# A change to a kernel

A Trainium2 kernel in raw Bass. Each change is traced through the code before it is run; then its result is given, and at the end why.

## The inputs

From the reference program:

~~~python
D_MODEL = 1024
BATCH = 1
SEQ = 512
DEPTH = 2
CHUNK = 64
EPS = 1e-6
HEAD_DIM = 64
H_A = D_MODEL // (2 * HEAD_DIM)
A_PREV_CHUNKS = 8
MAX_REL_DIST = 256
H_B = D_MODEL // (2 * HEAD_DIM)
H_B_KV = H_B // 4
B_WINDOW = 128
B_PREV_CHUNKS = B_WINDOW // CHUNK
ATTN_PROJ = 3 * H_A * HEAD_DIM + H_B * HEAD_DIM + 2 * H_B_KV * HEAD_DIM
D_INNER = 2 * D_MODEL
SSM_HEAD_DIM = 64
SSM_HEADS = D_INNER // SSM_HEAD_DIM
SSM_GROUPS = 4
SSM_STATE = 128
SSM_CONV = 4
SSD_CHUNK = 64
SSM_CONV_CH = D_INNER + 2 * SSM_GROUPS * SSM_STATE
SSM_PROJ = D_INNER + SSM_CONV_CH + SSM_HEADS
D_FF = ((8 * D_MODEL // 3 + 127) // 128) * 128
FFN_CONV = 3
N_A_LAYERS = DEPTH // 2
N_B_LAYERS = DEPTH - N_A_LAYERS
CONV_WIDTH = 31
DIFF_HEADS = 8
DIFF_HEAD_DIM = 64
DIFF_V_DIM = 2 * DIFF_HEAD_DIM
ROT_DIM = DIFF_HEAD_DIM // 4
ROPE_THETA = 500000.0
Q_BLOCK = 128
MEM_TOKENS = 256
MEM_HEADS = 4
MEM_HEAD_DIM = D_MODEL // MEM_HEADS
FFN_HIDDEN = -(-(8 * D_MODEL) // (3 * 256)) * 256
def setup_inputs(seed=0):
    out = dict(first_inputs(seed))
    for name, value in second_inputs(seed + 1).items():
        if name != "x":
            out[name + "_2"] = value
    return out
def setup_inputs(seed=0):
    import zlib
    import numpy as np
    out = dict(_drawn_inputs(seed))
    spreads = {}
    factors = {'q_norm_a': 7.153,
     'k_norm_a': 7.672,
     'q_norm_b': 5.0,
     'k_norm_b': 4.255,
     'ffn_conv_b': 3.245,
     'norm_mix_2': 5.823,
     'norm_mem_2': 8.0,
     'norm_ffn_2': 4.509,
     'norm_final_2': 25.63,
     'conv_b_pw1_2': 8.0,
     'conv_b_dw_2': 4.812,
     'conv_ln_g_2': 4.957,
     'conv_ln_b_2': 8.0,
     'conv_b_pw2_2': 5.491,
     'kv_norm_2': 6.828,
     'diff_lambda_q1_2': 3.634,
     'diff_lambda_k1_2': 7.067,
     'diff_lambda_k2_2': 7.846,
     'diff_subln_g_2': 170.124,
     'sinks': 64.0}
    for name, (base, spread) in spreads.items():
        noise = np.random.default_rng([zlib.crc32(name.encode()), seed]).standard_normal(out[name].shape)
        drawn = base * np.exp(spread * noise) if base else spread * noise
        out[name] = __import__('jax').numpy.asarray(drawn.astype(out[name].dtype))
    for name, factor in factors.items():
        out[name] = (out[name] * factor).astype(out[name].dtype)
    return out
~~~

## The kernel

This version passes the check below. Parts that the changes do not touch are left out, as marked.

~~~python
import math
from contextlib import ExitStack
import numpy as np
import concourse.bass as bass
from concourse import mybir
F32 = mybir.dt.float32
F32R = mybir.dt.float32r
BF16 = mybir.dt.bfloat16
I32 = mybir.dt.int32
ALU = mybir.AluOpType
ACT = mybir.ActivationFunctionType
AX_X = mybir.AxisListType.X
ds = bass.ds
P = 128
S = 512
D = 1024
KD = D // P
# ... lines 18 to 25 left out
M = 256
# ... lines 27 to 31 left out
BANKS = 4
# ... lines 33 to 35 left out
RING = 4
PROBS = 4
# ... lines 38 to 60 left out
NCST = sum(n for _, n in CONSTS)
# ... lines 62 to 69 left out
        self.slab0, self.chunk0 = slab0, chunk0
# ... lines 71 to 78 left out
        st = Stream(name, chunks, kc, slab, chunk)
# ... lines 80 to 104 left out
ALL = ("attn", "ffn0", "ssm", "ffn1", "conf", "mem0", "glu0", "diff", "mem1", "glu1", "final")
OF = {"attn": ("attn_in", "attn_out0", "attn_out1"), "ffn0": ("ffn_in0", "ffn_out0"), "ssm": ("ssm_in", "ssm_out"),
      "ffn1": ("ffn_in1", "ffn_out1"), "conf": ("pw1", "mem_k0", "mem_v0", "pw2"), "mem0": ("mem_q0", "mem_out0"),
      "glu0": ("glu_in0", "glu_out0"), "diff": ("diff_in", "mem_kv1", "diff_out"),
      "mem1": ("mem_q1", "mem_out1"), "glu1": ("glu_in1", "glu_out1"), "final": ()}
GAIN = {"attn": "norm_mix0", "ffn0": "norm_ffn0", "ssm": "norm_mix1", "ffn1": "norm_ffn1", "conf": "norm_mix2_0",
        "mem0": "norm_mem2_0", "glu0": "norm_ffn2_0", "diff": "kv_norm", "mem1": "norm_mem2_1",
        "glu1": "norm_ffn2_1", "final": "norm_final"}
def build(nc, A, out, stages=ALL):
# ... lines 114 to 116 left out
    with ExitStack() as ctx:
        sems = {}
        def sem(name):
            if name not in sems:
                sems[name] = ctx.enter_context(nc.semaphore(name))
            return sems[name]
        base = (nc.sbuf_base + 63) // 64 * 64
        cursor = [base]
        def sb(name, shape, dt=F32):
            t = nc.alloc_sbuf_tensor_at(name, list(shape), dt, offset=cursor[0])
            n = int(np.prod(shape[1:])) * (2 if dt == BF16 else 4)
            cursor[0] += (n + 31) // 32 * 32
            assert cursor[0] <= nc.sbuf_usable_end, (name, cursor[0] - nc.sbuf_usable_end)
            return t
# ... lines 131 to 178 left out
        rel_t = sb("rel_t", [P, 8, 640])
# ... lines 180 to 182 left out
        cst = sb("cst", [P, NCST])
# ... lines 184 to 186 left out
        m_v = sb("m_v", [P, M // P, D])
        behind_m = cursor[0]
        cursor[0] = a_common
        d_q = sb("d_q", [P, KD, S])
        cursor[0] = behind_m
        d_k = sb("d_k", [P, RING, S])
# ... lines 193 to 199 stand in the diff
        lam_e = sb("lam_e", [P, 4])
        o_r = sb("o_r", [P, NT * KD])
# ... lines 202 to 242 left out
        bank = [ctx.enter_context(nc.psum_tensor(f"bank{i}", [P, 512], F32)) for i in range(8)]
# ... lines 244 to 248 left out
        w_landed = [sem(f"w_landed{i}") for i in range(SLOTS)]
        w_split = sem("w_split")
        w_half = sem("w_half")
        w_used = sem("w_used")
        bank_free = sem("bank_free")
        const_first, const_in = sem("const_first"), sem("const_in")
        x_in = [sem(f"x_in{c}") for c in range(KD)]
        init_done = sem("init_done")
        x_sq, x_hi, x_lo, x_acc = (sem(n) for n in ("x_sq", "x_hi", "x_lo", "x_acc"))
        acc_zero = sem("acc_zero")
        nrm_sum, nrm_root, nrm_ready = (sem(n) for n in ("nrm_sum", "nrm_root", "nrm_ready"))
        dve_step = sem("dve_step")
        f_tap, f_conv, f_silu, f_prod, f_hi, f_lo = (sem(n) for n in ("f_tap", "f_conv", "f_silu", "f_prod", "f_hi", "f_lo"))
        out_ready, out_done = sem("out_ready"), sem("out_done")
        q_sq, q_sum, q_root, q_rec, q_bc, q_ready = (
            sem(n) for n in ("q_sq", "q_sum", "q_root", "q_rec", "q_bc", "q_ready"))
        b_score, b_max, b_exp, b_sink, b_turn, b_copied, b_pv, b_rec, b_otok, b_ot, b_oh, b_ol = (
            sem(n) for n in ("b_score", "b_max", "b_exp", "b_sink", "b_turn", "b_copied", "b_pv", "b_rec", "b_otok", "b_ot",
                             "b_oh", "b_ol"))
        v_turned, v_ready = sem("v_turned"), sem("v_ready")
        a_score, a_max, a_exp, a_prob, a_turn, a_pt, a_pv, a_oh, a_ol = (
            sem(n) for n in ("a_score", "a_max", "a_exp", "a_prob", "a_turn", "a_pt", "a_pv", "a_oh", "a_ol"))
        cst_in, cst_ready, sink_in, sink_ready, rel_done = (
            sem(n) for n in ("cst_in", "cst_ready", "sink_in", "sink_ready", "rel_done"))
        rel_in = [sem(f"rel_in{h}") for h in range(8)]
# ... lines 274 to 326 left out
        def released(k):
# ... lines 328 to 332 left out
            if kind == "values":
                return v_ready, 2 + VALUES.index(n) + 1
# ... lines 335 to 349 left out
        def mem_units():
            units, groups = [], []
            for h in range(KD // 2):
                first = len(units)
                for t in range(NT):
                    scores = [(m_q[:, 2 * h + k, t * P:(t + 1) * P], m_k[:, 2 * h + k, :], 0, M) for k in range(2)]
                    u = Unit(scores, M, 0.0625)
                    u.pv = [(m_v[:, kt, (2 * h + d) * P:(2 * h + d + 1) * P], kt, 2 * h + d, 0, P, t)
# ... lines 358 to 362 left out
        def diff_units():
            units, groups = [], []
            for h in range(KD):
                first = len(units)
                for t in range(NT):
                    nk = P * (t + 1)
                    for comp in range(2):
                        lo, hi = 64 * comp, 64 * comp + 64
                        u = Unit([(d_q[lo:hi, h, t * P:(t + 1) * P], d_k[lo:hi, h % RING, 0:nk], 0, nk),
                                  (ident_b[:], masks_b[:, 1, :], nk - P, P)], nk, 0.125)
                        u.pv = [(d_v[:, h % RING, kt * P:(kt + 1) * P], kt, h, 0, P, t) for kt in range(t + 1)]
# ... lines 374 to 376 left out
        UNITS["diff"] = diff_units()
# ... lines 378 to 395 left out
        m_landed, m_half, m_split = sem("m_landed"), sem("m_half"), sem("m_split")
        r_rot, r_t, r_c, r_done = sem("r_rot"), sem("r_t"), sem("r_c"), sem("r_done")
# ... lines 398 to 403 stand in the diff
            sem(n) for n in ("c_gate", "c_sig", "c_dia", "c_pe", "c_step", "c_done", "c_out"))
        c_msum, c_mrow, c_cent, c_csq, c_vsum, c_rec, c_norm, c_silu = (
            sem(n) for n in ("c_msum", "c_mrow", "c_cent", "c_csq", "c_vsum", "c_rec", "c_norm", "c_silu"))
        s_padded, s_tap, s_conv, s_v, s_e, s_e0, s_tp, s_tokd, s_eld = (
            sem(n) for n in ("s_padded", "s_tap", "s_conv", "s_v", "s_e", "s_e0", "s_tp", "s_tokd", "s_eld"))
        s_made, s_taken, s_xw_d, s_xd_d, s_scaled = (sem(n) for n in ("s_made", "s_taken", "s_xw_d", "s_xd_d", "s_scaled"))
        s_bc, s_exp, s_mask, s_dec, s_cp, s_m, s_y, s_yb, s_yz, s_sq, s_sum, s_root, s_rec, s_dia, s_spread, s_yn = (
            sem(n) for n in ("s_bc", "s_exp", "s_mask", "s_dec", "s_cp", "s_m", "s_y", "s_yb", "s_yz", "s_sq", "s_sum",
                             "s_root", "s_rec", "s_dia", "s_spread", "s_yn"))
        s_added = sem("s_added")
        s_yh, s_yl, s_zd, s_split, s_low = (sem(n) for n in ("s_yh", "s_yl", "s_zd", "s_split", "s_low"))
        block = ctx.enter_context(nc.Block())
        @block.sync
        def _(sp):
            def load_stream(st):
                w = A["w_" + st.name]
                def turn(i, chunks):
                    for j in range(chunks):
                        for t in range(st.per):
# ... lines 423 to 426 left out
                            src = w[ds(4 * i + j, 1), :, ks] if not isinstance(i, int) \
                                else w[4 * i + j:4 * i + j + 1, :, ks]
                            sp.dma_start(w_raw[:, slot, 0:st.width], src.rearrange("a p n -> (a p) n")) \
# ... lines 430 to 438 left out
        def _(pool):
# ... lines 440 to 444 left out
            pool.affine_select(out=ident[:], in_=ident[:], compare_op=ALU.not_equal, fill=1.0, base=0,
# ... lines 446 to 451 left out
            def attn_stream(st):
                for c in range(st.chunks):
                    if 3 <= c < 11:
                        pool.dma_start(rel_t[:, c - 3, :], A["rel_t"][c - 3]).then_inc(rel_in[c - 3], 16)
                    if 6 <= c < 14:
# ... lines 457 to 460 left out
                        pool.tensor_scalar(rel_t[:, h, :], rel_t[:, h, :], 8.0, None, ALU.mult).then_inc(rel_done, 1)
                        pool.wait_ge(rel_done, 2 * h + 1)
                        pool.tensor_tensor(rel_t[:, h, S:], rel_t[:, h, S:], masks_b[:, 0, :], ALU.add).then_inc(rel_done, 1)
# ... lines 464 to 525 left out
            def ssm_scan():
                for n in range(KI):
# ... lines 528 to 531 left out
                    for g, r in late_items(n):
                        if r == 3:
                            ssm_inputs(g)
                        elif r == 5:
                            ssm_values(g)
                        elif r >= 7:
# ... lines 538 to 545 left out
        def _(pe):
# ... lines 547 to 549 left out
            def gemm(st, hi, lo, n, ready, after=None, peel=0, tail=0, start=0, stop=None, after_i=None):
                def chunk(c, j, i):
                    b = bank[(st.chunk0 + j) % BANKS][:, 0:n]
                    pe.wait_ge(bank_free, st.chunk0 + c + 1)
                    k = 0
                    for t, nb in enumerate(st.slabs):
                        slot = (st.slab0 + j * st.per + t) % SLOTS
                        pe.wait_ge(w_split, SLOTS + st.slab0 + c * st.per + t + 1)
                        for q in range(nb):
# ... lines 559 to 564 left out
                            pe.matmul(b, wh, lo[:, k, 0:n], start=False, stop=False)
# ... lines 566 to 577 left out
            def v_turn(src, v, new, n, bnk):
                pe.wait_ge(bank_free, new)
                pe.wait_ge(v_ready, v + 1)
                for t in range(n // P):
                    mm = pe.transpose(bnk[:, t * P:(t + 1) * P], src[:, t * P:(t + 1) * P], ident[:])
                mm.then_inc(v_turned, 1)
            def attention(units, groups, peers=1, out=None):
# ... lines 585 to 604 left out
                def turn(m):
                    u = units[peers * (m + 1) - 1]
                    src = a_prob_t[:, peers * m % PROBS, :]
# ... lines 608 to 614 left out
                def outputs(m):
# ... lines 616 to 622 left out
                    for v, kt, ch, lo, hi, t in u.pv:
                        mm = pe.matmul(bank[5 + ch % 2][lo:hi, t * P:(t + 1) * P], v,
# ... lines 625 to 645 left out
            def attn():
                st, first, wo = ST["attn_in"], ST["attn_out0"], ST["attn_out1"]
                x0 = KD * nrm[0]
                def projections():
                    for c in range(18):
# ... lines 651 to 653 left out
                        pe.wait_ge(bank_free, BANKS + place - 1)
# ... lines 655 to 665 left out
                    for c in range(KD):
# ... lines 667 to 669 left out
                        pe.wait_ge(bank_free, BANKS + place - 1)
# ... lines 671 to 682 left out
                def feed(n):
                    for _ in range(n):
                        next(work, None)
# ... lines 686 to 694 left out
                def values(c):
                    pe.wait_ge(bank_free, BANKS + st.chunk0 + c + 1)
# ... lines 697 to 710 left out
                def score(m):
# ... lines 712 to 717 left out
                    for half in range(2):
                        lo, hi = 64 * half, 64 * half + 64
                        q = b_q[lo:hi, pair - 4 if is_rel(m) else 4 + pair, t * P:(t + 1) * P]
                        k = b_k[lo:hi, pair - 4 if is_rel(m) else 4, k0:k0 + nk]
# ... lines 722 to 732 left out
                def outputs(m):
                    pair, t = m // NT, m % NT
                    k0, nk = keys_of(m)
                    if t == 0:
                        pe.wait_ge(v_ready, 2 + 1 + max(pair - 3, 0))
# ... lines 738 to 740 left out
                    for half in range(2):
# ... lines 742 to 744 left out
                        for kt in range(nk // P):
                            v0 = k0 + kt * P + 64 * half
                            mm = pe.matmul(bank[6][:, o:o + 64], b_pt[:, u % 4, kt * P:(kt + 1) * P], b_v[:, vs, v0:v0 + 64],
                                           start=(kt == 0), stop=(kt == nk // P - 1), skip_group_check=True)
                    mm.then_inc(b_pv, 1)
                for x in range(SLOT0):
                    feed(EARLY[x])
# ... lines 752 to 755 left out
                for m in range(BM + 2):
                    if m < BM:
                        score(m)
                    for f in range(3):
                        x = SLOT0 + 3 * m + f
                        feed(attn_fed(x) - attn_fed(x - 1))
# ... lines 762 to 770 left out
            def mem(l):
                gemm(ST[f"mem_q{l}"], xh, xl, S, x_ready(KD * nrm[0]), first_sum, peel=4)
                keep_clock(6)
                pe.wait_ge(bank_free, BANKS + ST[f"mem_q{l}"].chunk0 + KD)
                pe.wait_ge(v_ready, 2 + vt[0])
# ... lines 776 to 778 left out
            def diff():
                st, kv, wo = ST["diff_in"], ST["mem_kv1"], ST["diff_out"]
                units, _ = UNITS["diff"]
                x0 = KD * nrm[0]
                u0, t0, g0, v0 = au[0], at[0], ag[0], vt[0]
                def chunk(st, c, hi, lo, n, ready):
# ... lines 785 to 787 left out
                    pe.wait_ge(bank_free, BANKS + place - 1)
                    pe.wait_ge(w_split, SLOTS + st.slab0 + c + 1)
                    for k in range(KD):
# ... lines 791 to 794 left out
                        pe.matmul(b, wh, lo[:, k, 0:n], start=False, stop=False)
# ... lines 796 to 812 left out
                    for c in range(KD, 2 * KD):
                        yield from chunk(kv, c, m_hi, m_lo, M, lambda k: None)
                work = projections()
# ... lines 816 to 832 stand in the diff
                def score(m):
                    if m % NT == 0:
                        pe.wait_ge(r_done, 2 + 2 * (m // NT + 1))
# ... lines 836 to 844 left out
                def turn(m):
                    src = a_prob_t[:, 2 * m % PROBS, :]
# ... lines 847 to 849 left out
                    for kt in range(m % NT + 1):
                        mm = pe.transpose(bank[4][:, kt * P:(kt + 1) * P], src[:, kt * P:(kt + 1) * P], ident[:])
                    mm.then_inc(a_turn, 1)
                def outputs(m):
                    h = m // NT
                    if m % NT == 0:
                        pe.wait_ge(v_ready, 2 + v0 + h + 1)
# ... lines 857 to 875 left out
                def turn_memory(c):
                    v = v0 + c
                    if c == KD:
                        pe.wait_ge(o_raw, KD)
                    pe.wait_ge(bank_free, BANKS + kv.chunk0 + c + 1)
                    pe.wait_ge(v_ready, v + 1)
                    src = d_turn[:, c % 2 * M:(c % 2 + 1) * M]
                    for t in range(M // P):
                        mm = pe.transpose(bank[5 + c % 2][:, t * P:(t + 1) * P], src[:, t * P:(t + 1) * P], ident[:])
                    mm.then_inc(v_turned, 1)
# ... lines 886 to 896 stand in the diff
                    if m < DM:
                        score(m)
# ... lines 899 to 911 stand in the diff
                        out(s - 2)
                    feed(n)
                feed(8 * 4 * KD)
                work = memory_values()
                for c in range(KD, 2 * KD):
                    feed(8)
# ... lines 918 to 930 left out
                pe.wait_ge(bank_free, BANKS + wo.chunk0)
                gemm(wo, oh, ol, S, lambda k: pe.wait_ge(a_ol, g0 + k + 1))
            def conf():
                st, mk, mv = ST["pw1"], ST["mem_k0"], ST["mem_v0"]
                x0, g0 = KD * nrm[0], ag[0]
                def chunk(st, c, hi, lo, n, ready):
                    place = st.chunk0 + c
                    b = bank[place % BANKS][:, 0:n]
# ... lines 939 to 941 left out
                    for k in range(KD):
# ... lines 943 to 946 left out
                        pe.matmul(b, wh, lo[:, k, 0:n], start=False, stop=False)
# ... lines 948 to 951 left out
                def values(half):
                    pe.wait_ge(bank_free, mv.chunk0 + 2 * half + 2)
                    for pair in range(KD // 2):
                        o = mv.slab0 + 4 * half + pair
                        pe.wait_ge(w_split, SLOTS + o + 1)
                        for t in range(M // P):
                            b = bank[(mv.chunk0 + 2 * half + t) % BANKS]
# ... lines 959 to 976 left out
                def feed(n):
                    for _ in range(n):
                        next(work, None)
# ... lines 980 to 982 left out
                def conv(p):
                    pe.wait_ge(bank_free, BANKS + st.chunk0 + 2 * p + 2)
# ... lines 985 to 1004 left out
                for p in range(1, KD):
# ... lines 1006 to 1011 left out
                    elif p == KD - 2:
                        feed(KD)
                mean(KD - 3)
                feed(6 * KD)
                mean(KD - 2)
                feed(2 * KD)
                mean(KD - 1)
                for c in range(KD):
                    feed(1)
# ... lines 1021 to 1023 left out
                feed(2 * KD)
                gemm(ST["pw2"], oh, ol, S, lambda k: pe.wait_ge(a_ol, g0 + k + 1))
                ag[0] += KD
            def ssm():
                st = ST["ssm_in"]
                of = lambda t: slice(t * P, (t + 1) * P)
                def item(g, r):
# ... lines 1031 to 1034 left out
                    if r < 4 or r == 5:
                        src = s_xbc[:, 8 + 4 * g + r] if r < 4 else s_xbc[:, g]
                        for t in range(NT):
                            mm = pe.transpose(b[:, of(t)], src[:, of(t)], ident[:])
                    elif r == 4:
# ... lines 1040 to 1047 left out
                def after(c, j):
# ... lines 1049 to 1051 left out
                    if c == 29:
                        pe.wait_ge(s_v, 1)
                        for n, src in enumerate((s_dt[:, 0, :], s_acs, s_dt[:, 1, :])):
                            for t in range(NT):
                                pe.transpose(bank[4][:, (NT * n + t) * SSMH:(NT * n + t + 1) * SSMH], src[:, of(t)],
# ... lines 1057 to 1059 left out
                    if c == 26:
                        pe.wait_ge(bank_free, BANKS + st.chunk0 + 24)
# ... lines 1062 to 1085 left out
                def heads_out(f):
# ... lines 1087 to 1094 left out
                    for t in range(NT):
                        for half in range(2):
                            k, lo = 2 * f + half, 64 * half
                            h = slice(k % 8 * 64, k % 8 * 64 + 64)
                            mm = pe.matmul(y[lo:lo + 64, of(t)], s_xt[g % 2][:, t, h], s_dk[:, k % 4, of(t)],
                                           start=True, stop=(t == 0), skip_group_check=True)
                        for half in range(2 if t else 0):
                            k, lo = 2 * f + half, 64 * half
                            h = slice(k % 8 * 64, k % 8 * 64 + 64)
                            mm = pe.matmul(y[lo:lo + 64, of(t)], s_st[g % 2][:, t - 1, h], s_ea[:, k % 4, of(t)],
# ... lines 1105 to 1125 left out
                pe.wait_ge(bank_free, BANKS + st.chunk0 + st.chunks)
# ... lines 1127 to 1143 left out
            def x_ready(base):
                return lambda k: pe.wait_ge(x_lo, base + k + 1)
# ... lines 1146 to 1158 left out
            for s in stages:
                if s == "attn":
                    attn()
                elif s.startswith("mem"):
                    mem(int(s[3]))
                elif s == "diff":
                    diff()
                elif s == "conf":
                    conf()
                elif s == "ssm":
                    ssm()
                elif s.startswith("ffn"):
                    ffn("ffn_in" + s[3], "ffn_out" + s[3])
                elif s.startswith("glu"):
                    ffn("glu_in" + s[3], "glu_out" + s[3])
                elif s == "final":
                    norm_sum()
        @block.vector
        def _(dve):
# ... lines 1178 to 1199 left out
            def residual(st, gain, bias=None):
                zero_acc()
                k0 = KD * nrm[0]
                def chunk(c, j, i):
                    b = bank[(st.chunk0 + j) % BANKS]
# ... lines 1205 to 1209 left out
                    dve.wait_ge(bank_free, BANKS + st.chunk0 + c + 1)
# ... lines 1211 to 1217 left out
            def attention(units, groups, peers=1, out=None, lam=None):
# ... lines 1219 to 1222 left out
                for s_ in range(U + 6):
# ... lines 1224 to 1239 left out
                    if 0 <= r < U:
# ... lines 1241 to 1248 left out
                        elif r % 2 == 0:
                            step(dve.tensor_scalar(pr, pr, a_stat[:, 4, cs], None, ALU.mult))
                        else:
                            step(dve.tensor_scalar(a_stat[:, 4, cs], a_stat[:, 4, cs], lam, None, ALU.mult))
# ... lines 1253 to 1266 left out
            def mem(l, s):
                q = ST[f"mem_q{l}"]
                norm_recip()
                def query(c, j, i):
                    dve.wait_ge(w_used, SLOTS + q.slab0 + c + 1)
                    dve.tensor_tensor(row(m_q, c), bank[(q.chunk0 + j) % BANKS][:], rstd[:], ALU.mult)\
                        .then_inc(bank_free, 1)
                each(dve, KD, query)
                attention(*UNITS["mem"])
                residual(ST[f"mem_out{l}"], new_x(nxt[s]))
            def diff(s):
                st, kv = ST["diff_in"], ST["mem_kv1"]
                units, _ = UNITS["diff"]
                u0, t0, g0, v0 = au[0], at[0], ag[0], vt[0]
                lam = lam_e[:, 3:4]
                c_rope = acc[:]
                two_pi = 2.0 * math.pi
                c1 = 6.28125
                c2 = float(np.float32(np.round((two_pi - c1) * 2 ** 21) / 2 ** 21))
                c3 = float(np.float32(two_pi - c1 - c2))
# ... lines 1287 to 1293 stand in the diff
                    step(dve.tensor_scalar(turns, turns, magic, None, ALU.subtract))
                    for part in (c1, c2, c3):
                        step(dve.scalar_tensor_tensor(ang, turns, -part, ang, ALU.mult, ALU.add))
                    dve.tensor_scalar(ang, ang, 3.1415925, -3.1415925, ALU.min, ALU.max).then_inc(tab_red, 1)
                def tables():
                    dve.wait_ge(tab_sin, 2)
                    step(dve.tensor_tensor(turns, turns, turns, ALU.mult))
                    dve.tensor_scalar(cosine[:], turns, -2.0, 1.0, ALU.mult, ALU.add).then_inc(tab_done, 1)
# ... lines 1302 to 1309 left out
                def evict(c):
                    if c < 3 * KD:
# ... lines 1312 to 1314 left out
                        if c % 3 == 2:
                            if h:
                                dve.wait_ge(v_turned, v0 + h)
                            dst = d_turn
                        else:
                            dst = d_q[:, h, :] if c % 3 else d_k[:, h % RING, :]
# ... lines 1321 to 1327 left out
                    else:
                        dve.wait_ge(v_turned, v0 + c if c == KD else v0 + c - 1)
# ... lines 1330 to 1332 left out
                    while done[0] < min(diff_fed(m, f) // KD, 4 * KD):
                        evict(done[0])
                        done[0] += 1
# ... lines 1336 to 1344 stand in the diff
                    dve.tensor_tensor(dst, dst, c_rope, ALU.add).then_inc(r_done, 1)
                def peak(m):
                    for n in (2 * m, 2 * m + 1):
# ... lines 1348 to 1352 left out
                def weigh(m):
# ... lines 1354 to 1362 left out
                    step(dve.tensor_scalar(a_stat[:, 4, nx], a_stat[:, 4, nx], lam, None, ALU.mult))
                    dve.scalar_tensor_tensor(first, second, a_stat[:, 4, nx], first, ALU.mult, ALU.add)\
                        .then_inc(a_prob, 1)
                def raw(g):
                    dve.wait_ge(a_pv, t0 + NT * (g + 1))
                    dve.tensor_copy(d_q[:, g, :], bank[5][:]).then_inc(o_raw, 1)
# ... lines 1369 to 1374 left out
                def normed(g):
                    dve.wait_ge(o_bc, g + 1)
                    dve.scalar_tensor_tensor(d_q[:, g, :], d_q[:, g, :], col("subln"), bank[4 + 3 * (g % 2)][:],
                                             ALU.mult, ALU.mult).then_inc(o_new, 1)
                def lower(g):
# ... lines 1380 to 1385 stand in the diff
                    dve.scalar_tensor_tensor(ol[:, c, :], xt[:, c, :], col("norm_mix2_1", c),
                                             oh[:, c, :].bitcast(F32), ALU.mult, ALU.subtract).then_inc(y_lo, 1)
                angles()
                norm_recip()
                evict(0)
                tables()
                evict(1)
                rope(0, 0)
                evict(2)
                rope(0, 1)
                done[0] = 3
# ... lines 1397 to 1431 left out
            def ssm(s):
# ... lines 1433 to 1435 left out
                def steps_in():
                    dve.wait_ge(w_used, SLOTS + st.slab0 + SSM_FIRST)
                    dve.wait_ge(bank_free, BANKS + st.chunk0 + SSM_FIRST - 1)
                    dve.tensor_tensor(t(0), bank[(st.chunk0 + SSM_FIRST - 1) % BANKS][0:32, :], rstd[0:32, :], ALU.mult)\
                        .then_inc(bank_free, 1)
                    dve.wait_ge(bank_free, BANKS + st.chunk0 + SSM_FIRST)
# ... lines 1442 to 1466 left out
                def halves():
# ... lines 1468 to 1470 left out
                    for lo in (32, 96):
                        dve.tensor_tensor(s_pair[lo:lo + 32, :], s_acs, s_pair[0:32, :].bitcast(F32), ALU.subtract)\
# ... lines 1473 to 1480 left out
                def taps(c, j, i):
                    b = bank[(st.chunk0 + j) % BANKS]
# ... lines 1483 to 1491 left out
                def gate(c, j, i):
# ... lines 1493 to 1495 left out
                    dve.tensor_tensor(row(s_z, c - SSM_FIRST), bank[(st.chunk0 + j) % BANKS][:], rstd[:], ALU.mult)\
# ... lines 1497 to 1565 left out
            def conf(s):
# ... lines 1567 to 1571 left out
                def gated(p):
                    a, g = bank[(st.chunk0 + 2 * p) % BANKS], bank[(st.chunk0 + 2 * p + 1) % BANKS]
# ... lines 1574 to 1577 left out
                def entered(p):
                    dve.wait_ge(c_sig, p + 1)
                    dve.wait_ge(bank_free, BANKS + st.chunk0 + 2 * p + 1)
# ... lines 1581 to 1583 left out
                    dve.scalar_tensor_tensor(c_u[:, p % 4, CONVW - 1:], c_a[:, p % 2, :], col("pw1_b", 2 * p),
                                             bank[(st.chunk0 + 2 * p + 1) % BANKS][:], ALU.add, ALU.mult).then_inc(bank_free, 1)
                taken = [0]
                at_tap = {}
                def tap(p, n):
                    if n == 0:
                        dve.wait_ge(c_pe, p + 1)
                        dve.wait_ge(bank_free, BANKS + st.chunk0 + 2 * p + 2)
# ... lines 1592 to 1602 left out
                def key(c):
                    dve.wait_ge(w_used, SLOTS + mk.slab0 + c + 1)
                    dve.tensor_copy(m_k[:, c, :], bank[(mk.chunk0 + c) % BANKS][:, 0:M]).then_inc(bank_free, 1)
# ... lines 1606 to 1652 left out
            def attn(s):
# ... lines 1654 to 1695 left out
                def peak(m):
# ... lines 1697 to 1699 left out
                    for half in range(2):
                        u = 2 * m + half
                        b = step_bank(m, half)[:, 0:nk]
                        if is_rel(m):
# ... lines 1704 to 1706 left out
                            bias, floor = rel_t[:, h, S - P * t:S - P * t + nk], -3.0e38
# ... lines 1708 to 1743 left out
            def ffn(si, so, s, conv):
# ... lines 1745 to 1750 left out
                def pairs(i, jj):
                    p = i * 2 + jj
                    bg, bu = bank[(st.chunk0 + 2 * jj) % BANKS], bank[(st.chunk0 + 2 * jj + 1) % BANKS]
# ... lines 1754 to 1764 left out
                    dve.wait_ge(bank_free, BANKS + st.chunk0 + 2 * p + 2)
# ... lines 1766 to 1776 left out
            dve.sem_inc(bank_free, BANKS)
            dve.sem_inc(w_split, SLOTS)
            dve.sem_inc(w_used, SLOTS)
            dve.sem_inc(v_ready, 2)
# ... lines 1781 to 1790 left out
            if set(stages) & {"attn", "diff", "ssm"}:
                dve.wait_ge(cst_in, 16)
                dve.tensor_copy(masks_b[:], cst[:, 0:3 * P].rearrange("p (a n) -> p a n", a=3)).then_inc(cst_ready, 1)
                dve.tensor_copy(pick[:], cst[:, 3 * P:3 * P + 64]).then_inc(cst_ready, 1)
                dve.tensor_copy(heads[:].rearrange("p (a n) -> p a n", n=64),
                                ident[0:32, 0:8].unsqueeze(2).broadcast_to([32, 8, 64])).then_inc(cst_ready, 1)
                dve.tensor_copy(alibi_b[:], cst[:, 3 * P + 64:].rearrange("p (a n) -> p a n", a=8)).then_inc(cst_ready, 1)
                dve.wait_ge(cst_ready, 5)
            nconv = 0
            for s in stages:
                if s == "attn":
                    attn(s)
                elif s.startswith("mem"):
                    mem(int(s[3]), s)
                elif s == "diff":
                    diff(s)
                elif s == "conf":
                    conf(s)
                elif s == "ssm":
                    ssm(s)
                elif s.startswith("ffn"):
                    ffn("ffn_in" + s[3], "ffn_out" + s[3], s, ("ffn_w" + s[3], "ffn_b" + s[3], nconv))
                    nconv += 1
                elif s.startswith("glu"):
                    ffn("glu_in" + s[3], "glu_out" + s[3], s, None)
                elif s == "final":
# ... lines 1817 to 1821 left out
        def _(act):
# ... lines 1823 to 1845 left out
            def residual(st, gain):
                k0 = KD * nrm[0]
                def chunk(c, j, i):
                    next_half(st, j, i)
                    act.wait_ge(bank_free, BANKS + st.chunk0 + c + 1)
# ... lines 1851 to 1896 left out
            a_aux = sem("a_aux")
# ... lines 1898 to 1904 left out
            def diff(s):
                st, kv = ST["diff_in"], ST["mem_kv1"]
                units, _ = UNITS["diff"]
                u0, t0, g0, v0 = au[0], at[0], ag[0], vt[0]
# ... lines 1909 to 1915 stand in the diff
                    o = st.slab0 + turned[0]
                    half(o, o % SLOTS, o // SLOTS + 1)
                    turned[0] += 1
# ... lines 1919 to 1924 stand in the diff
                def powers(m):
                    for n in (2 * m, 2 * m + 1):
# ... lines 1927 to 1939 left out
                def square(g):
# ... lines 1941 to 1943 left out
                    act.activation(sq[:, 0, :], d_q[:, g, :], ACT.Square).then_inc(o_sq, 1)
                def memory_value(c):
                    act.wait_ge(v_turned, v0 + c + 1)
                    act.activation(m_v[:, :, ds((c - KD) * P, P)],
                                   bank[5 + c % 2][:, 0:M].rearrange("p (a n) -> p a n", n=P), ACT.Copy)\
                        .then_inc(v_ready, 1)
                def upper(g):
                    act.wait_ge(o_new, g + 1)
                    act.activation(oh[:, g, :], d_q[:, g, :], ACT.Copy, scale=1.0 - LAMBDA_INIT)\
# ... lines 1953 to 1957 left out
                next_slab()
                norm_root()
# ... lines 1960 to 1967 stand in the diff
                        powers(m)
                    slabs_fed(m, 1)
# ... lines 1970 to 1972 left out
                        value(h)
                    slabs_fed(m, 2)
# ... lines 1975 to 1980 stand in the diff
                for c in range(KD, 2 * KD):
                    next_slab()
# ... lines 1983 to 1999 left out
            def ssm(s):
# ... lines 2001 to 2005 left out
                def taps(c, j, i):
                    b = bank[(st.chunk0 + j) % BANKS]
# ... lines 2008 to 2013 left out
                def decay_sums():
# ... lines 2015 to 2019 left out
                    for lo in (0, 64):
                        act.activation(s_pair[lo:lo + 32, :], s_acs, ACT.Copy).then_inc(s_split, 1)
                    for lo in range(0, P, 32):
                        act.activation(s_one[lo:lo + 32, :], ident[lo:lo + 32, lo:lo + 32], ACT.Copy).then_inc(s_split, 1)
                def gate(c, j, i):
# ... lines 2025 to 2029 left out
                    act.wait_ge(bank_free, BANKS + st.chunk0 + c + 1)
# ... lines 2031 to 2039 left out
                def taken(g, r):
# ... lines 2041 to 2047 left out
                    src = bank[5][:]
                    if r < 4:
                        dst, src = s_xt[g % 2][:, :, r * P:(r + 1) * P], src.rearrange("p (a n) -> p a n", n=P)
                    else:
                        dst = {4: s_cb[g % 2][:], 5: s_xbc[:, g, :], 6: s_st[g % 2][:, 0, :]}[r]
                    act.activation(dst, src, ACT.Copy).then_inc(s_taken, 1)
# ... lines 2054 to 2094 left out
            def conf(s):
# ... lines 2096 to 2108 left out
                def gate(p):
                    act.wait_ge(c_gate, p + 1)
                    b = bank[(st.chunk0 + 2 * p + 1) % BANKS]
# ... lines 2112 to 2165 left out
            def attn(s):
# ... lines 2167 to 2172 left out
                def square(c):
                    n = NORMED.index(c)
                    g, i = place_of(c)
                    act.wait_ge(bank_free, BANKS + st.chunk0 + c + 1)
# ... lines 2177 to 2187 left out
                def value(c):
                    act.wait_ge(v_turned, VALUES.index(c) + 1)
                    act.activation(b_v[:, value_slot(c), :], bank[7][:], ACT.Copy).then_inc(v_ready, 1)
# ... lines 2191 to 2253 left out
            def ffn(si, so, s, conv):
                norm_root()
                if s == "ffn1":
                    act.dma_start(m_in[:], A["memt"]).then_inc(m_landed, 16)
                f0 = ffns[0]
                ffns[0] += KF
                with act.Fori(0, KF // 2) as i:
                    for jj in range(2):
                        p = i * 2 + jj
                        next_half(ST[si], 2 * jj, i)
                        act.wait_ge(bank_free, BANKS + ST[si].chunk0 + 2 * p + 1)
# ... lines 2265 to 2280 left out
            if set(stages) & {"attn", "diff", "ssm"}:
                act.dma_start(cst[:], A["cst"]).then_inc(cst_in, 16)
            if "attn" in stages:
                act.dma_start(sink_c[:], A["sinks"].rearrange("(a n) -> a n", a=1).broadcast_to([P, 8]))\
# ... lines 2285 to 2292 left out
            for s in stages:
                if s == "attn":
                    attn(s)
                elif s.startswith("mem"):
                    mem(int(s[3]), s)
                elif s == "diff":
                    diff(s)
                elif s == "conf":
                    conf(s)
                elif s == "ssm":
                    ssm(s)
                elif s.startswith("ffn"):
                    ffn("ffn_in" + s[3], "ffn_out" + s[3], s, ("ffn_w" + s[3], "ffn_b" + s[3], k))
                    k += 1
                elif s.startswith("glu"):
                    ffn("glu_in" + s[3], "glu_out" + s[3], s, None)
                elif s == "final":
# ... lines 2310 to 2314 left out
def pack(w):
    k, n = w.shape
    if k % (SLAB * P) and k > SLAB * P:
        w = np.concatenate([w, np.zeros((-k % (SLAB * P), n), w.dtype)], 0)
# ... lines 2319 to 2322 left out
    return np.ascontiguousarray(w.reshape(k // (4 * P), 4, P, n // S, S).transpose(3, 0, 2, 1, 4)).reshape(-1, P, 4 * S)
def fcol(v):
    return np.ascontiguousarray(np.asarray(v).reshape(-1, P).T)
# ... lines 2326 to 2332 stand in the diff
    causal = np.where(m > p, MASKED, 0.0)
    decay = np.where(m < p, MASKED, 0.0)
    heads = (p // 64 + 30 == np.arange(64)[None, :]) * 1.0
    m = np.arange(256)[None, :]
    gone = ((p < 64) & (m >= 192)) | ((p >= 64) & (m < 64))
    alibi = [np.where(gone, MASKED, -8.0 * 2.0 ** -(h + 1) * np.abs(p - m + P)) for h in range(8)]
# ... lines 2339 to 2351 stand in the diff
    parts = [kb, qb[:, 0:P], vb, qb[:, P:]]
    for pair in range(4):
        cs = slice(pair * P, (pair + 1) * P)
        parts += [qa[:, cs], ka[:, cs], va[:, cs]]
    return np.concatenate(parts, 1)
def layout(I):
    A = {}
    A["cst"] = constants()
    reach = np.maximum(np.arange(640)[None, :] - np.arange(P)[:, None] - 256, 0)
    A["rel_t"] = np.ascontiguousarray(np.asarray(I["relpos_table"])[0][:, ::-1][:, reach])
    A["sinks"] = np.ascontiguousarray(np.asarray(I["sinks"][0]).reshape(2, 4).T.reshape(-1))
# ... lines 2363 to 2367 left out
    A["memt"] = np.ascontiguousarray(np.asarray(I["mem_2"])[0].T.reshape(KD, P, M).transpose(1, 0, 2))
# ... lines 2369 to 2375 left out
    A["w_diff_in"] = pack(np.concatenate([heads(I["w_k_shared_2"]), heads(I["diff_w_q_2"][0]),
                                          heads(I["w_v_shared_2"])], 2).reshape(D, 3 * D))
    A["w_diff_out"] = pack(I["diff_w_o_2"][0])
# ... lines 2379 to 2385 stand in the diff
    A["w_ssm_in"] = pack(np.concatenate([bc, xs, dt, np.zeros((D, P - SSMH), np.float32), z], 1))
    A["w_ssm_out"] = pack(I["ssm_w_out"][0])
# ... lines 2388 to 2393 left out
    on_heads = lambda v: np.concatenate([v, np.zeros(P - SSMH, np.float32)])[:, None]
# ... lines 2395 to 2420 left out
    full = np.zeros((P, NCOL), np.float32)
# ... lines 2422 to 2429 left out
    A = layout({name: np.asarray(value) for name, value in inputs.items()})
# ... lines 2431 to 2437 left out
~~~

## The check

Each version is built for the chip and then run in the instruction-level simulator with its race detector on. The run must end, and the outputs must be finite and agree with the reference within bounds. A version can fail by a data race, a semaphore race, a deadlock, NaN or inf, wrong values, a read of memory that it has not written, or a refusal by the build. The simulator fills memory that was never written with NaN and refuses most reads of bytes that still belong to an earlier tile.

## Change 1, to the kernel above

~~~diff
--- before.py
+++ after.py
@@ -193,7 +193,7 @@
         d_v = sb("d_v", [P, RING, S])
         cosine = sb("cosine", [P, S])
         sine = sb("sine", [P, S])
-        rot = sb("rot", [P, P])
+        d_rot = m_v[:, 0, 0:S]
         freq = sb("freq", [P, 1])
         lam_v = d_q[:, 0, 0:256].rearrange("p (a n) -> p a n", a=4)
         lam_t = d_q[:, 1, 0:128].rearrange("p (a n) -> p a n", a=2)
@@ -398,6 +398,7 @@
         y_hi, y_lo = sem("y_hi"), sem("y_lo")
         tab_in, tab_pos, tab_red, tab_sin, tab_done = (sem(n) for n in ("tab_in", "tab_pos", "tab_red", "tab_sin", "tab_done"))
         lam_in, lam_sum, lam_exp = sem("lam_in"), sem("lam_sum"), sem("lam_exp")
+        r_clear = sem("r_clear")
         o_dia, o_bc = sem("o_dia"), sem("o_bc")
         o_raw, o_sq, o_sum, o_root, o_new = (sem(n) for n in ("o_raw", "o_sq", "o_sum", "o_root", "o_new"))
         c_gate, c_sig, c_dia, c_pe, c_step, c_done, c_out = (
@@ -816,17 +817,10 @@
                 def feed(n):
                     for _ in range(n):
                         next(work, None)
-                def turn_rope(h, query):
-                    pe.wait_ge(bank_free, BANKS + st.chunk0 + 3 * h + query + 1)
-                    if query:
-                        pe.wait_ge(r_t, 2 * h + 1)
-                    elif h:
-                        pe.wait_ge(v_ready, 2 + v0 + h)
-                    src = d_q[:, h, :] if query else d_k[:, h % RING, :]
-                    pe.matmul(bank[6][:], rot[:], src, start=True, stop=True).then_inc(r_rot, 1)
                 def turn_value(h):
                     pe.wait_ge(bank_free, BANKS + st.chunk0 + 3 * h + 3)
-                    pe.wait_ge(r_t, 2 * h + 2)
+                    if h:
+                        pe.wait_ge(v_ready, 2 + v0 + h)
                     for t in range(NT):
                         mm = pe.transpose(bank[6][:, t * P:(t + 1) * P], d_turn[:, t * P:(t + 1) * P], ident[:])
                     mm.then_inc(v_turned, 1)
@@ -886,11 +880,7 @@
                 feed(8)
                 norm_sum()
                 feed(12)
-                pe.wait_ge(tab_done, 1)
-                turn_rope(0, 0)
-                feed(6)
-                turn_rope(0, 1)
-                feed(2)
+                feed(8)
                 for m in range(DM + 2):
                     i, s = m % NT, m // NT + 1
                     n = diff_fed(m, 1) - diff_fed(m, 0)
@@ -899,13 +889,9 @@
                     feed(n)
                     if i == 0 and s <= KD:
                         turn_value(s - 1)
-                    if i == 1 and s < KD:
-                        turn_rope(s, 0)
                     if 1 <= m <= DM:
                         turn(m - 1)
                     feed(n)
-                    if i == 2 and s < KD:
-                        turn_rope(s, 1)
                     if m >= 2:
                         outputs(m - 2)
                     if i == 3 and 2 <= s <= KD:
@@ -1287,7 +1273,7 @@
                 magic = 1.5 * 2 ** 23
                 ang, turns = d_t[:, 0, :], d_t[:, 1, :]
                 def angles():
-                    dve.wait_ge(tab_in, 48)
+                    dve.wait_ge(tab_in, 32)
                     step(dve.tensor_copy(ang, pos_i))
                     step(dve.tensor_scalar(ang, ang, freq[:, 0:1], None, ALU.mult))
                     step(dve.tensor_scalar(turns, ang, 1.0 / two_pi, magic, ALU.mult, ALU.add))
@@ -1336,9 +1322,9 @@
                 def rope(h, query):
                     n = 2 * h + query
                     dst = d_q[:, h, :] if query else d_k[:, h % RING, :]
-                    dve.wait_ge(r_rot, n + 1)
+                    dve.wait_ge(r_rot, 64 * (n + 1))
                     dve.wait_ge(r_done, 2 + n)
-                    dve.tensor_tensor(c_rope, bank[6][:], sine[:], ALU.mult).then_inc(r_t, 1)
+                    dve.tensor_tensor(c_rope, d_rot, sine[:], ALU.mult).then_inc(r_t, 1)
                     dve.tensor_tensor(dst, dst, cosine[:], ALU.mult).then_inc(r_c, 1)
                     dve.wait_ge(r_c, n + 1)
                     dve.wait_ge(r_t, n + 1)
@@ -1380,6 +1366,7 @@
                     dve.wait_ge(a_oh, g0 + g + 1)
                     dve.scalar_tensor_tensor(ol[:, g, :], d_q[:, g, :], 1.0 - LAMBDA_INIT, oh[:, g, :].bitcast(F32),
                                              ALU.mult, ALU.subtract).then_inc(a_ol, 1)
+                dve.memset(d_rot, 0.0).then_inc(r_clear, 1)
                 mixing()
                 for c in range(KD):
                     dve.wait_ge(y_hi, c + 1)
@@ -1909,7 +1896,6 @@
                 ang, turns = d_t[:, 0, :], d_t[:, 1, :]
                 act.dma_start(pos_i, A["pos"].broadcast_to([P, S])).then_inc(tab_in, 16)
                 act.dma_start(freq[:], A["freq"]).then_inc(tab_in, 16)
-                act.dma_start(rot[:], A["rot"]).then_inc(tab_in, 16)
                 act.dma_start(d_q[:, 0, 0:256], A["lam"].broadcast_to([P, 256])).then_inc(lam_in, 16)
                 turned = [LEAD]
                 def next_slab():
@@ -1919,6 +1905,17 @@
                 def slabs_fed(m, f):
                     while turned[0] <= 4 * KD and diff_fed(m, f) >= KD * (turned[0] - LEAD) + 6:
                         next_slab()
+                def swap_halves(h, query):
+                    n = 2 * h + query
+                    act.wait_ge(bank_free, BANKS + st.chunk0 + 3 * h + query + 1)
+                    if n:
+                        act.wait_ge(r_t, n)
+                    else:
+                        act.wait_ge(r_clear, 1)
+                    src = d_q[:, h, :] if query else d_k[:, h % RING, :]
+                    for lo in (0, 8, 64, 72):
+                        other = lo ^ 8
+                        act.dma_start(d_rot[lo:lo + 8, :], src[other:other + 8, :]).then_inc(r_rot, 16)
                 def value(h):
                     act.wait_ge(v_turned, v0 + h + 1)
                     act.activation(d_v[:, h % RING, :], bank[6][:], ACT.Copy).then_inc(v_ready, 1)
@@ -1960,8 +1957,10 @@
                 act.wait_ge(tab_red, 1)
                 act.activation(sine[:], ang, ACT.Sin).then_inc(tab_sin, 1)
                 act.activation(turns, ang, ACT.Sin, scale=0.5).then_inc(tab_sin, 1)
+                swap_halves(0, 0)
                 next_slab()
                 next_slab()
+                swap_halves(0, 1)
                 for m in range(DM + 2):
                     i, h = m % NT, m // NT
                     if m < DM:
@@ -1975,6 +1974,8 @@
                     if i == 2 and h >= 1:
                         square(h - 1)
                     slabs_fed(m, 3)
+                    if i < 2 and h + 1 < KD:
+                        swap_halves(h + 1, i)
                 while turned[0] < 4 * KD + 1:
                     next_slab()
                 square(KD - 1)
@@ -2326,7 +2327,7 @@
 def interleave(w, half):
     k = w.shape[0]
     return np.ascontiguousarray(w.reshape(k, 2, half // P, P).transpose(0, 2, 1, 3)).reshape(k, 2 * half)
-EXTRA = {"ssm": ("cst",), "attn": ("cst", "rel_t", "sinks"), "conf": ("memt",), "diff": ("memt", "cst", "pos", "freq", "rot", "lam")}
+EXTRA = {"ssm": ("cst",), "attn": ("cst", "rel_t", "sinks"), "conf": ("memt",), "diff": ("memt", "cst", "pos", "freq", "lam")}
 def constants():
     p, m = np.arange(P)[:, None], np.arange(P)[None, :]
     chunk = np.where((p < 64) & (m >= 64), MASKED, 0.0)
@@ -2339,13 +2340,11 @@
     return np.concatenate([chunk, causal, decay, heads] + alibi, 1).astype(np.float32)
 def rotary():
     freq = np.zeros((P, 1), np.float32)
-    rot = np.zeros((P, P), np.float32)
     for base in (0, 64):
         for i in range(8):
-            freq[base + i] = freq[base + 8 + i] = 500000.0 ** (-i / 8)
-            rot[base + 8 + i, base + i] = -1.0
-            rot[base + i, base + 8 + i] = 1.0
-    return freq, rot
+            freq[base + 8 + i] = 500000.0 ** (-i / 8)
+            freq[base + i] = -freq[base + 8 + i]
+    return freq
 def attn_in_cols(w):
     qa, ka, va, qb, kb, vb = np.split(w, [512, 1024, 1536, 2048, 2176], axis=1)
     qb = qb.reshape(-1, 2, 4, 64).transpose(0, 2, 1, 3).reshape(-1, 512)
@@ -2379,7 +2378,7 @@
     A["pos"] = np.ascontiguousarray(I["positions_2"])
     A["lam"] = np.stack([I["diff_lambda_q1_2"][0], I["diff_lambda_k1_2"][0], I["diff_lambda_q2_2"][0],
                          I["diff_lambda_k2_2"][0]]).reshape(1, 256)
-    A["freq"], A["rot"] = rotary()
+    A["freq"] = rotary()
     A["w_pw1"] = pack(interleave(I["conv_w_pw1_2"][0], D))
     A["w_pw2"] = pack(I["conv_w_pw2_2"][0])
     z, xs, bc, dt = np.split(I["ssm_w_in"][0], [DIN, 2 * DIN, 2 * DIN + 2 * NGRP * NSTATE], axis=1)
~~~

### Trace

1. Hunks in order.
- `rot` goes and `d_rot = m_v[:, 0, 0:S]` comes.
- Semaphore `r_clear` is new.
- PE loses `turn_rope`. `turn_value` swaps its `r_t` wait for `v_ready`.
- PE loses `pe.wait_ge(tab_done, 1)`, both first turns (feed total 8 stays) and the two turns in the loop.
- `tab_in` 48 becomes 32.
- `rope` waits on `r_rot` at `64 * (n + 1)` and reads `d_rot` instead of bank 6.
- DVE clears `d_rot` first.
- ACT drops the `rot` load and gains `swap_halves`, called at (0,0), (0,1) and in the loop.
- Host side: `EXTRA`, the signs in `rotary`, and `A["freq"]`.

2. Arithmetic. The old product is `rot.T @ src`: row base+i got −src[base+8+i] and row base+8+i got +src[base+i]. The new swap copies rows 8–15 to 0–7 and back, likewise 72–79 and 64–71, since `lo ^ 8` gives 8, 0, 72, 64. The minus sign moves to `freq[base + i] = -freq[base + 8 + i]`, so sine is negated on the low rows. Cosine is 1 − 2·sin²(half angle), which is even. Range reduction rounds to nearest with the magic constant and clamps to ±3.1415925, so negative angles are served alike. Other rows have frequency 0, sine 0 and a cleared `d_rot`, giving 0. Values agree.

3. Bytes of `d_rot`. `m_v` is float32 [128, 2, 1024]; the view takes 512 columns, 2 KiB per partition, matching `d_q[:, h, :]` in shape and dtype. Is it live? mem0 read it two stages earlier. In diff its writer is `memory_value(c)` for c = 8..15, the first at columns 0–127. That waits `v_turned` from `turn_memory(8)`, which has `pe.wait_ge(o_raw, KD)`. DVE posts the eighth `o_raw` in `raw(7)`, which waits on outputs of head 7, hence on rotated keys and queries. The late overwrite therefore follows the last read. Space falls by 512 bytes.

4. Clearing. `dve.memset(d_rot, 0.0).then_inc(r_clear, 1)` precedes everything in diff, and ACT waits `r_clear` 1 when n = 0. Untouched rows reach the first reader through r_clear, the DMA and r_rot. No unwritten bytes remain.

5. Count on `r_rot`. Each swap issues four DMAs of 16, so 64. Could a later batch fill an earlier count? Batch n waits `r_t` ≥ n, posted by rope n−1 after it passed `64 * n`. Batch 0 gives 64, batch 7 reaches 512, batch 15 reaches 1024. Only one batch is in flight, so the full sum means all four landed; the Trainium skill's DMA page makes the full increment the sign of landed data. `tab_in` now has two loads, 32. Both counts hold.

6. Source rows. The DMA reads `src` after `bank_free` reaches the eviction of chunk 3h+query, the same count the old matmul used. `rope` multiplies `dst` in place only after `r_rot`, so the DMA has finished reading. `d_rot` is rewritten only after `r_t`. SBUF-to-SBUF copies on the ACT queue, without cast, are legal.

7. Bank 6. The rope products leave it. `turn_value(h)` must follow ACT's read of value h−1: `pe.wait_ge(v_ready, 2 + v0 + h)` does that. For h = 0 the remaining printed gate is the `bank_free` wait; earlier users lie in earlier stages.

8. The removed wait `pe.wait_ge(tab_done, 1)`: what did it order? `tables()` ends with `dve.tensor_scalar(cosine[:], ...).then_inc(tab_done, 1)` and has no wait after it. In the old chain PE waited `tab_done`, then issued the matmul posting `r_rot`, and DVE's `rope(0, 0)` waited `r_rot`. That wait made the cosine write complete before `dve.tensor_tensor(dst, dst, cosine[:], ALU.mult)`.

Does the new chain do the same? DVE order is `evict(0)`, `tables()`, `evict(1)`, `rope(0, 0)`. ACT's `swap_halves(0, 0)` waits `bank_free` for chunk 0, posted by `evict(0)`, and `r_clear`, posted at the start. ACT runs it after the two Sin activations, which depend on `tab_red`. None of these follows the cosine write. So `r_rot` can reach 64 before cosine is complete. `wait_ge(r_done, 2 + 0)` concerns the initial count or earlier ropes, not cosine. `r_t` and `r_c` are waited after the cosine read.

9. Does the DVE queue itself close it? Between the writer and the reader stand `evict(1)` and the sine multiply. The Trainium skill's VectorE page says the DRAIN is a start-to-start gap and does not make a same-engine read-after-write safe; it measures that one intervening op removes the stale read on the chip, but that is timing, not a semaphore. This kernel waits after many of its dependent DVE ops (`step`, `r_c`, `cst_ready`), which gives an order that a race detector demands. Part of `evict` is left out; its printed waits concern `v_turned`, and no printed line waits `tab_done` any more. The sine read is covered by `tab_sin` 2 inside `tables`. For `rope(0, 1)`, batch 1 follows `r_t` 1 and `evict(1)`, so only the first rope is exposed.

10. Deadlock. ACT now blocks at the end of step m = 4h for chunk 3(h+1), and at 4h+1 for chunk 3(h+1)+1 and `r_t` 2(h+1)+1. The old PE needed the same chunks at steps 4h+1 and 4h+2, when `turn(m - 1)` needs only powers already done. Whether DVE calls `rope(h+1, 0)` before it needs the powers of step 4h+2 stands in left-out lines, so a hang stays possible but unshown. At the tail h = 7 makes no swap, so swaps end at (7,1).

11. Weighing. Arithmetic, aliasing and counts come out sound. The deleted `tab_done` wait leaves the cosine table written and read on DVE with nothing ordering the pair, and it is met at the first rope, before any loop hang. The forecast is a reported data race on `cosine`; a hang in the ACT loop is second.

Verdict before the run: it fails with a data race (chance of passing: 21 in 100).

### Result

The version failed with a data race.

~~~text
RaceCondition: Single-core race (core 0)
READ(cosine_98) without proper synchronization with prior op WRITE(cosine_98) which is DVE instruction #1464, but this READ is only synchronized with DVE instructions through #1463.
Prior Instruction I-15656 : DVE TensorScalarPtr wait:S[dve_step]>=135 out=[dt.float32@cosine_98_set:[[512, 128], [1, 512]]] in=[dt.float32@d_v_97_set+1024:[[2048, 128], [1, 512]], -2, 1] op0=AluOpType.mult reverse0=False op1=AluOpType.add reverse1=False apply_transpose=False is_tensor_scalar_addr=False is_scalar_tensor_tensor=False is_tensor_tensor_scan=False negate_second_output=False  update:S[tab_done]++1
Current Instruction I-15662 : DVE TensorTensor out=[dt.float32@d_k_96_set:[[2048, 128], [1, 512]]] in=[dt.float32@d_k_96_set:[[2048, 128], [1, 512]], dt.float32@cosine_98_set:[[512, 128], [1, 512]]] op=AluOpType.mult  update:S[r_c]++1
~~~

## Trying a fix

Steps 8 and 9 found it: the prior write #1464, the `TensorScalarPtr` updating `tab_done`, is the end of `tables()`; the unsynchronized read, updating `r_c`, is the cosine product of `rope(0, 0)`, covered only through #1463. DVE must itself wait for `tab_done` 1.

~~~diff
--- before.py
+++ after.py
@@ -1378,4 +1378,5 @@
                 tables()
                 evict(1)
+                dve.wait_ge(tab_done, 1)
                 rope(0, 0)
                 evict(2)
~~~

The wait stands after the only `tab_done` increment and before the first cosine read, so it orders that read and all later ropes, and it cannot deadlock. No count or space total changes. The remaining risk is a fault hidden behind the first: ACT's swaps in the loop could wait for a rope that left-out DVE lines place behind a wait on ACT. The old PE schedule makes that unlikely. Chance of passing: 82 in 100.

The patched version passed the check.

The run confirms the cause and that the ACT loop with its swaps ends in the simulator; the patched version was not run on a chip. The patch cures the fault and keeps the whole change. It gives up the overlap of the cosine write's completion with the start of `rope(0, 0)`; a place directly after `tables()` would also keep `evict(1)` waiting. The forecast's worry that ACT's swaps might wait for a later rope was a guess at left-out DVE lines.

## Why change 1 failed

The rule that decides the case comes from the message: being issued in program order on DVE does not synchronize a read with an earlier write; a wait on its completion does. Before the change the order went through PE, where `pe.wait_ge(tab_done, 1)` stood ahead of the matmul that raised `r_rot`. The VectorE page measured that one intervening DVE op removes the stale read, so a chip would likely have read correct values (not run).

The trace in hindsight. Step 8 decided it: it asked what the deleted `tab_done` wait had ordered and found nothing left in its place. Step 9 then rejected queue order as a substitute, as the message does. Recounted: batches of 64 reach 512 at n = 7 and 1024 at n = 15; `tab_in` 32 is two loads; `rot` was 512 bytes per partition; the swaps end at (7,1).

Step 10's possible hang rested on left-out lines. The patched version keeps the same ACT loop and finished, so that doubt is settled for the check. Step 7's h = 0 case leaned on unseen earlier stages; the pass shows no fault there in the simulator.

To carry over. When a change moves work from one engine to another and deletes that engine's waits, list for each deleted wait every pair of accesses that it ordered, a write before a read as well as a read or a write before an overwrite, including a pair on one same third engine that was ordered only by the detour.
